# A change to a kernel

A Trainium2 kernel in Tile for eight cores. Each change is traced through the code before it is run; then its result is given, and at the end why.

## The inputs

From the reference program:

~~~python
D_MODEL = 1024
BATCH = 1
SEQ = 1024
DEPTH = 2
MEM_LEN = 256
EPS = 1e-6
Q_BLOCK = 128
A_HEADS = 8
A_QK_DIM = 64
A_V_DIM = 2 * A_QK_DIM
A_WIDTH = A_HEADS * A_V_DIM
B_WIDTH = D_MODEL // 2
CONV_W = 3
C_HEADS = 12
C_DIM = 128
C_WIDTH = C_HEADS * C_DIM
X_HEADS = 4
X_DIM = 128
X_WIDTH = X_HEADS * X_DIM
EVEN_MIX = A_WIDTH + B_WIDTH + X_WIDTH
ODD_MIX = C_WIDTH + X_WIDTH
EVEN_IN = 4 * A_WIDTH + 4 * B_WIDTH + 2 * X_WIDTH
ODD_IN = 4 * C_WIDTH + C_HEADS + 2 * X_WIDTH
kernel_name = "hybrid_diffattn_shortconv_fox_memxattn"
_drawn_inputs = setup_float32
def setup_float32(seed: int = 0) -> dict:
    key = jax.random.key(0)
    ks = jax.random.split(key, 32)
    it = iter(range(32))
    ne = (DEPTH + 1) // 2
    no = DEPTH // 2
    def nrm(shape, scale):
        return scale * jax.random.normal(ks[next(it)], shape, jnp.float32)
    def gain(shape):
        return 1.0 + 0.02 * jax.random.normal(ks[next(it)], shape, jnp.float32)
    return {
        "x": nrm((BATCH, SEQ, D_MODEL), 1.0),
        "mem": nrm((BATCH, MEM_LEN, D_MODEL), 1.0),
        "e_norm_g": gain((ne, D_MODEL)),
        "e_w_in": nrm((ne, D_MODEL, EVEN_IN), D_MODEL ** -0.5),
        "e_w_out": nrm((ne, EVEN_MIX, D_MODEL), EVEN_MIX ** -0.5),
        "e_a_q_norm_g": gain((ne, A_QK_DIM)),
        "e_a_k_norm_g": gain((ne, A_QK_DIM)),
        "e_a_lambda": nrm((ne, 4, A_QK_DIM), 0.1),
        "e_a_out_norm_g": gain((ne, A_V_DIM)),
        "e_b_conv_w": nrm((ne, CONV_W, B_WIDTH), CONV_W ** -0.5),
        "e_b_conv_b": nrm((ne, B_WIDTH), 0.02),
        "e_x_q_norm_g": gain((ne, X_DIM)),
        "e_x_k_norm_g": gain((ne, X_DIM)),
        "e_mem_norm_g": gain((ne, D_MODEL)),
        "e_w_mem_kv": nrm((ne, D_MODEL, 2 * X_WIDTH), D_MODEL ** -0.5),
        "o_norm_g": gain((no, D_MODEL)),
        "o_w_in": nrm((no, D_MODEL, ODD_IN), D_MODEL ** -0.5),
        "o_w_out": nrm((no, ODD_MIX, D_MODEL), ODD_MIX ** -0.5),
        "o_c_q_norm_g": gain((no, C_DIM)),
        "o_c_k_norm_g": gain((no, C_DIM)),
        "o_c_forget_b": 3.0 + nrm((no, C_HEADS), 0.5),
        "o_x_q_norm_g": gain((no, X_DIM)),
        "o_x_k_norm_g": gain((no, X_DIM)),
        "o_mem_norm_g": gain((no, D_MODEL)),
        "o_w_mem_kv": nrm((no, D_MODEL, 2 * X_WIDTH), D_MODEL ** -0.5),
    }
def setup_float32(seed=0):
    import zlib
    import numpy as np
    out = dict(_drawn_inputs(seed))
    spreads = {}
    factors = {'e_norm_g': 3.353,
     'e_a_q_norm_g': 8.0,
     'e_a_k_norm_g': 8.0,
     'e_a_out_norm_g': 8.0,
     'e_b_conv_b': 8.0,
     'e_x_q_norm_g': 8.0,
     'e_x_k_norm_g': 8.0,
     'e_mem_norm_g': 8.0,
     'o_norm_g': 8.0,
     'o_c_q_norm_g': 8.0,
     'o_c_k_norm_g': 8.0,
     'o_x_q_norm_g': 8.0,
     'o_x_k_norm_g': 8.0,
     'o_mem_norm_g': 8.0}
    for name, (base, spread) in spreads.items():
        noise = np.random.default_rng([zlib.crc32(name.encode()), seed]).standard_normal(out[name].shape)
        drawn = base * np.exp(spread * noise) if base else spread * noise
        out[name] = __import__('jax').numpy.asarray(drawn.astype(out[name].dtype))
    for name, factor in factors.items():
        out[name] = (out[name] * factor).astype(out[name].dtype)
    return out
def setup_inputs():
    return {k: jnp.asarray(v).astype(jnp.bfloat16) for k, v in setup_float32(0).items()}
~~~

## The kernel

This version passes the check below. Parts that the changes do not touch are left out, as marked.

~~~python
import bisect
import contextlib
import math
import concourse.bass as bass
from concourse import mybir
F32 = mybir.dt.float32
F16 = mybir.dt.float16
BF16 = mybir.dt.bfloat16
ALU = mybir.AluOpType
ACT = mybir.ActivationFunctionType
AX = mybir.AxisListType
GROUPS = [list(range(8))]
EPS = 1e-6
BIG = 1.0e30
def bc(ap, axis, n):
    a = ap.unsqueeze(axis)
    shape = list(a.shape)
    shape[axis] = n
    return a.broadcast_to(shape)
# ... lines 20 to 22 left out
class Plan:
# ... lines 24 to 30 left out
        self.slots = {}
    DEPTH = {"p": 2, "t": 2, "s": 4}
    def slot(self, tag, name):
# ... lines 34 to 43 left out
    def cells(self, ap):
        dims = list(ap.ap)
        ps, off = max(1, dims[0][0]), ap.offset
        if not isinstance(off, int):
# ... lines 48 to 55 left out
    def note(self, kind, name, args, kw):
        out = kw.get("out", args[0] if args else None)
        if out is None or not hasattr(out, "ap"):
# ... lines 59 to 61 left out
        ops = [a for a in ops if hasattr(a, "ap") and hasattr(a, "tensor")]
# ... lines 63 to 68 left out
        if kind == "P":
            d = max(0.04, n * (0.000513 if self.free["P"] > 28 else 0.00083))
# ... lines 71 to 73 left out
        elif kind == "V":
# ... lines 75 to 77 left out
            else:
                d = 0.065 + n * (0.00052 if half and "copy" in name else 0.00104)
# ... lines 80 to 133 left out
    def add(self, prio, gen, keys=(), kind=""):
        self.gens.append([prio, gen, self.end if self.gens else 0.0, list(keys), kind])
    def run(self):
        while self.gens:
            now = self.free["P"]
            best = None
            for q in self.gens:
                if any(k not in self.done for k in q[3]):
# ... lines 142 to 148 stand in the diff
            if best is None:
                raise ValueError([(q[0], [k for k in q[3] if k not in self.done]) for q in self.gens])
            q = best[1]
            self.free["P"] = max(now, best[2]) if best[2] < 1e9 else now
            self.end = best[2]
            try:
                with self.tc.high_priority() if q[1].gi_code.co_name.startswith("exch") else contextlib.nullcontext():
                    r = next(q[1])
            except StopIteration:
                self.gens.remove(q)
                continue
            LOG.append((best[2], self.free["P"], self.end, q[1].gi_code.co_name, q[0]))
            q[2] = self.end
            q[4], q[3] = (r[0], r[1:]) if isinstance(r, tuple) else (r or "", ())
# ... lines 163 to 172 left out
def kernel(tc, ins, outs):
# ... lines 174 to 182 left out
    v, s, g, pe = (Eng(plan, e, k) for e, k in ((nc.vector, "V"), (nc.scalar, "A"), (nc.gpsimd, "G"), (nc.tensor, "P")))
# ... lines 184 to 186 left out
    with contextlib.ExitStack() as st:
        cp = st.enter_context(tc.sbuf_pool(name="cp", bufs=1))
        wp = st.enter_context(tc.sbuf_pool(name="wp", bufs=1))
        w2 = st.enter_context(tc.sbuf_pool(name="w2", bufs=2))
        w3 = st.enter_context(tc.sbuf_pool(name="w3", bufs=3))
        pS = st.enter_context(tc.psum_pool(name="pS", bufs=4))
        pP = st.enter_context(tc.psum_pool(name="pP", bufs=2))
        pT = st.enter_context(tc.psum_pool(name="pT", bufs=2))
        def big(n):
            r = []
            for c in range(0, n, 512):
                t_ = pS.tile([128, 512], F32, name="big")
                plan.slot("s", t_[:].tensor.name)
# ... lines 200 to 203 left out
        def prj(dt=F32):
            t_ = pP.tile([128, 1024 if dt != F32 else 512], dt, name="prj")
            plan.slot("p", t_[:].tensor.name)
            return t_
        def tps(dt=F16):
            t_ = pT.tile([128, 1024 if dt != F32 else 512], dt, name="tps")
            plan.slot("t", t_[:].tensor.name)
            return t_
        def colload(dst, src, off, k0=0, k1=8):
            sync.dma_start(out=dst, in_=src[128 * k0:128 * k1, bass.ds(off, 128)].rearrange("(k p) c -> p k c", p=128))
        xt, memt = [None] * 8, [None] * 2
        W0c = wp.tile([128, 8, 1024], F16, name="W0c", tag="W0c")
        W0 = W0c[:, :, 0:512]
        Wc = W0c[:, :, 512:1024].rearrange("p k (b c) -> p k b c", b=4)
        Wx = wp.tile([128, 8, 256], F16, name="Wx", tag="Wx")
        Wm = [wp.tile([128, 8, 256], F16, name="Wm0", tag="Wm"), None]
        WO0 = wp.tile([128, 16, 1024], BF16, name="WO0", tag="WO")
        xs = wp.tile([128, 1024], BF16, name="xs")
        XT = wp.tile([128, 6, 1024], BF16, name="XT", tag="W1")
        W1_ = [None]
        n_x = [0]
        W1s = wp.tile([128, 8, 512], BF16, name="W1s")
        Wf = wp.tile([128, 8, 12], BF16, name="Wf")
# ... lines 227 to 230 left out
        def loadx(t):
            xt[t] = xtile(f"xt{t}")
            sync.dma_start(out=xt[t], in_=x[0, 128 * t:128 * (t + 1), :])
            plan.landed("x", t)
# ... lines 235 to 240 left out
        for i_, (nm, key) in enumerate((("ge", "e_norm_g"), ("gme", "e_mem_norm_g"), ("gmo", "o_mem_norm_g"), ("go", "o_norm_g"))):
# ... lines 242 to 247 left out
        for i_, (nm, key) in enumerate((("exq", "e_x_q_norm_g"), ("exk", "e_x_k_norm_g"), ("ocq", "o_c_q_norm_g"),
# ... lines 249 to 258 left out
        small.append(lambda: sync.dma_start(out=fb[:], in_=ins["o_c_forget_b"][0].partition_broadcast(128)))
        def some(n):
            for _ in range(n):
                if small:
                    small.pop(0)()
        v.memset(prow[:], 0.0)
        grow = cp.tile([8, 128], BF16, name="grow")
        loadx(0)
        sync.dma_start(out=grow[:], in_=ins["e_norm_g"][0].rearrange("(k p) -> k p", p=128))
# ... lines 268 to 276 stand in the diff
        for t in range(2):
            memt[t] = xtile(f"memt{t}")
            sync.dma_start(out=memt[t], in_=mem[0, 128 * t:128 * (t + 1), :])
            plan.landed("m", t)
        loadx(3)
        for b in range(2):
            colload(Wm[0][:, :, 128 * b:128 * (b + 1)].bitcast(BF16), ins["e_w_mem_kv"][0], pair_s * 128 + 512 * b)
            some(4)
        plan.landed("Wm", 0)
        some(99)
        plan.landed("prow")
        def loader():
            loadx(4)
# ... lines 290 to 293 left out
            loadx(5)
# ... lines 295 to 298 left out
            loadx(6)
            loadx(7)
# ... lines 301 to 310 left out
            plan.landed("ldo")
# ... lines 312 to 315 left out
        def load_W1(src):
            nc_off = [hA, hA + 1536, hB + 1536, hA + 3072, hB + 3072, hA + 4608]
            W1 = W1_[0] = wp.tile([128, 8, 768], BF16, name="W1", tag="W1")
# ... lines 319 to 321 left out
            for i, off in enumerate(nc_off):
                gate(W1[0:1, 0, 128 * i:128 * i + 1], src)
                colload(W1[:, :, 128 * i:128 * (i + 1)], wi1, off)
            plan.landed("W1")
        def load_W1s(src):
            for i, off in enumerate([hB, pair_s * 128 + 6156, hB + 4608, pair_s * 128 + 6668]):
                gate(W1s[0:1, 0, 128 * i:128 * i + 1], src)
                colload(W1s[:, :, 128 * i:128 * (i + 1)], wi1, off)
            plan.landed("W1s")
            Wm[1] = wp.tile([128, 8, 256], F16, name="Wm1", tag="Wm")
# ... lines 332 to 336 left out
        ones16 = cp.tile([128, 128], F16, name="ones16")
        g.memset(ones16[:], 1.0)
        id16 = cp.tile([128, 128], F16, name="id16")
        g.affine_select(out=id16[:], in_=ones16[:], compare_op=ALU.is_equal, fill=0.0, base=0,
                        pattern=[[-1, 128]], channel_multiplier=1)
        idb = cp.tile([128, 128], BF16, name="idb")
        g.tensor_copy(out=idb[:], in_=id16[:])
        nhalf = cp.tile([128, 8], F32, name="nhalf")
        g.memset(nhalf[:], -0.5)
        def rstd(dst, src, n):
            w_ = dst.shape[1]
            g.tensor_scalar(out=dst, in0=src, scalar1=1.0 / n, scalar2=EPS, op0=ALU.mult, op1=ALU.add)
            g.tensor_tensor(out=dst, in0=dst, in1=nhalf[:, 0:w_] if dst.shape[0] == 128 else nhalf[0:dst.shape[0], 0:w_], op=ALU.pow)
        uT = [wp.tile([128, 8, 514], BF16, name=f"uT{h}", tag=f"uT{h}") for h in range(2)]
        K0 = wp.tile([128, 1024], F16, name="K0")
        QKVZ = [wp.tile([128, 512], F16, name=f"qkvz{t}") for t in range(8)]
        Q0 = [[wp.tile([128, 128], F16, name=f"Q0{j}_{b}") for b in range(3)] for j in range(2)]
# ... lines 354 to 357 left out
        def rms_tok(src, dst):
            jk = w2.tile([128, 1024], BF16, name="sqj", tag="junk", bufs=1)
            ss = w3.tile([128, 1], F32, name="ss")
            s.activation(out=jk[:], in_=src, func=ACT.Square, accum_out=ss[:])
            rstd(dst, ss[:], 1024)
        v.memset(uT[0][:, :, 0:2], 0.0)
        zb = cp.tile([128, 256], BF16, name="zb")
        g.memset(zb[:], 0.0)
        cmask = cp.tile([128, 128], BF16, name="cmask")
        g.affine_select(out=cmask[:], in_=zb[:, 0:128], compare_op=ALU.is_ge, fill=BIG, base=0,
# ... lines 368 to 373 left out
        AL = wp.tile([128, 1024], F32, name="AL", tag="AL")
        g.iota(AL[:], pattern=[[1, 1024]], base=-896, channel_multiplier=0, allow_small_or_imprecise_dtypes=True)
        v.tensor_scalar(out=AL[:], in0=AL[:], scalar1=slope[:], scalar2=-1.0, op0=ALU.mult, op1=ALU.mult)
# ... lines 377 to 383 left out
        P = {}
        pcol = cp.tile([128, 64], F32, name="pcol")
        ge, gme, gmo, go = (pcol[:, 8 * i_:8 * i_ + 8] for i_ in range(4))
        def pcols(a):
            tp = tps(BF16)
            if a == 0:
                pe.transpose(tp[:, 0:8], grow[:], idb[0:8, 0:8])
                v.tensor_copy(out=pcol[:, 0:8], in_=tp[:, 0:8])
            elif a == 1:
                pe.transpose(tp[:, 0:2], qrow[:], idb[0:2, 0:2])
                v.tensor_copy(out=pcol[:, 32:34], in_=tp[:, 0:2])
            else:
                pe.transpose(tp[:, 0:64], prow[:], idb[0:64, 0:64])
                v.tensor_copy(out=pcol[:, 8:32], in_=tp[:, 8:32])
                v.tensor_copy(out=pcol[:, 34:64], in_=tp[:, 34:64])
        def prod(name, a, b, c):
            t_ = cp.tile([128, 1], F32, name=name)
            v.tensor_scalar(out=t_[:], in0=pcol[:, prows[a]:prows[a] + 1], scalar1=pcol[:, prows[b]:prows[b] + 1], scalar2=c,
                            op0=ALU.mult, op1=ALU.mult)
            return t_
        def params():
            P["gA0"] = prod("gA0", "aqg", "akg", -0.125)
# ... lines 406 to 412 left out
        def params1():
            goutf = cp.tile([128, 128], F32, name="goutf")
            v.tensor_scalar(out=goutf[:], in0=gout[:], scalar1=(1.0 - lam_init) * 0.5, scalar2=None, op0=ALU.mult)
            P["goutf"] = goutf
            lp = cp.tile([128, 2, 64], F32, name="lp")
            lam4 = lamr[:].rearrange("p (a d) -> p a d", a=4)
            v.tensor_tensor(out=lp[:], in0=lam4[:, 0:4:2, :], in1=lam4[:, 1:4:2, :], op=ALU.mult)
            ls = cp.tile([128, 2], F32, name="ls")
            v.tensor_reduce(out=ls[:], in_=lp[:], axis=AX.X, op=ALU.add)
# ... lines 422 to 427 left out
        def params2():
            P["gX0"] = prod("gX0", "exq", "exk", 128 ** -0.5)
            P["gC1"] = prod("gC1", "ocq", "ock", -(128 ** -0.5))
            P["gX1"] = prod("gX1", "oxq", "oxk", 128 ** -0.5)
            P["cwf"], P["cbf"] = pcol[:, 40:43], pcol[:, 43:44]
            xsT = wp.tile([128, 8, 128], BF16, name="xsT")
            P["xsT"] = xsT
        def resid():
            tp = tps(BF16)
            for k in range(8):
                pe.transpose(tp[:, 128 * k:128 * (k + 1)], xs[:, 128 * k:128 * (k + 1)], idb[:])
            v.tensor_copy(out=P["xsT"][:], in_=tp[:].rearrange("p (k q) -> p k q", k=8))
        def consts1():
            smask2 = cp.tile([128, 2, 256], BF16, name="smask2")
            for p_ in range(2):
                g.affine_select(out=smask2[:, p_, :], in_=zb[:], compare_op=ALU.is_ge, fill=BIG,
# ... lines 444 to 450 left out
            P["onesb"], P["idf"] = onesb, idf
# ... lines 452 to 456 left out
            P["smask"], P["onesf"], P["tri"] = smask, onesf, tri
        def fold(W, gk, k, eng):
# ... lines 459 to 461 left out
            else:
                eng.tensor_scalar(out=wk, in0=wk.bitcast(BF16), scalar1=gk[:, k:k + 1], scalar2=None, op0=ALU.mult)
        mT = wp.tile([128, 8, 256], BF16, name="mT")
        mkT = [wp.tile([128, 256], F16, name=f"mkT{l}") for l in range(2)]
        mv = [wp.tile([128, 2, 128], F16, name=f"mv{l}") for l in range(2)]
        def mem_norm(t):
            rms_tok(memt[t], rsm[:, t:t + 1])
            g.tensor_scalar(out=rsm5[:, t:t + 1], in0=rsm[:, t:t + 1], scalar1=0.5, scalar2=None, op0=ALU.mult)
            tp = prj(BF16)
            for k in range(8):
                pe.transpose(tp[:, 128 * k:128 * (k + 1)], memt[t][:, 128 * k:128 * (k + 1)], idb[:])
# ... lines 473 to 475 left out
        def mem_kv(l):
# ... lines 477 to 479 left out
            ps = prj()
            pr = ps[:].rearrange("p (t c) -> p t c", t=2)
            for t in range(2):
                for k in range(8):
                    pe.matmul(pr[:, t, :], lhsT=mT[:, k, 128 * t:128 * (t + 1)], rhs=Wm[l][:, k, :],
                              start=(k == 0), stop=(k == 7))
            ksq = w2.tile([128, 2, 128], F32, name="ksq", tag="qsq", bufs=1)
            kss = w3.tile([128, 2], F32, name="kss")
            for t in range(2):
                s.activation(out=mv[l][:, t, :], in_=pr[:, t, 128:256], func=ACT.Copy, scale=rsm5[:, t:t + 1])
                s.activation(out=ksq[:, t, :], in_=pr[:, t, 0:128], func=ACT.Square, scale=rsm[:, t:t + 1], accum_out=kss[:, t:t + 1])
            rstd(kss[:], kss[:], 128)
            g.tensor_tensor(out=kss[:], in0=kss[:], in1=rsm[:], op=ALU.mult)
            kn = w2.tile([128, 2, 128], F16, name="kn")
            v.tensor_tensor(out=kn[:], in0=pr[:, :, 0:128], in1=bc(kss[:], 2, 128), op=ALU.mult)
            yield "t"
            tp = tps()
# ... lines 497 to 500 left out
        def silu2(src, n, name, bufs=2, scale=0.5):
            th = w2.tile([128, n], F32, name="th" + name, bufs=bufs)
            s.activation(out=th[:], in_=src, func=ACT.Tanh, scale=scale)
            z = w3.tile([128, n], F32, name="z" + name, bufs=1 if name == "c" else 3 if name in "dx" else 2)
            v.scalar_tensor_tensor(out=z[:], in0=th[:], scalar=1.0, in1=src, op0=ALU.add, op1=ALU.mult)
            return z
        def softmax_rows(S, bias, name):
            nm = None
            for b, c0, c1 in S:
                nm0, nm = nm, w3.tile([128, 1], F32, name="nm" + name, bufs=4)
                v.tensor_tensor_reduce(out=b, in0=b, in1=bias[:, c0:c1], scale=1.0, scalar=nm0[:] if nm0 else 3.0e38,
                                       op0=ALU.add, op1=ALU.min, accum_out=nm[:])
            Pt = w2.tile([128, 1024], F16, name="P" + name)
            l = w3.tile([128, 2], F32, name="l" + name)
            for i, (b, c0, c1) in enumerate(S):
                s.activation(out=Pt[:, c0:c1], in_=b, func=ACT.Exp, bias=nm[:], scale=-1.0, accum_out=l[:, i:i + 1])
            rl = w3.tile([128, 1], F32, name="rl" + name)
            if len(S) == 2:
                v.tensor_tensor(out=l[:, 0:1], in0=l[:, 0:1], in1=l[:, 1:2], op=ALU.add)
            v.reciprocal(out=rl[:], in_=l[:, 0:1])
            return Pt, rl
        def exp_rows(ps, n, nm, name, w, sign=-1.0):
            Pt = w2.tile([128, w], F16, name="P" + name)
# ... lines 524 to 532 left out
        def head_norm(src, a, d, name):
            qsq = w2.tile([128, a, d], F32, name="qsq" + name, tag="qsq", bufs=1)
            s.activation(out=qsq[:], in_=src, func=ACT.Square)
            qss = w3.tile([128, a], F32, name="qss" + name)
            v.tensor_reduce(out=qss[:], in_=qsq[:], axis=AX.X, op=ALU.add)
            rstd(qss[:], qss[:], d)
            return qss
        def pv_finish(Pt, rl, nblk, vfn, gz, dst, on_act):
            tp = tps()
            for kb in range(nblk):
                pe.transpose(tp[:, 128 * kb:128 * (kb + 1)], Pt[:, 128 * kb:128 * (kb + 1)], id16[:])
            PT = w2.tile([128, 1024], F16, name="PT", bufs=2)
            if on_act:
                s.copy(out=PT[:, 0:128 * nblk], in_=tp[:, 0:128 * nblk])
# ... lines 547 to 549 left out
            o = tps(F32)
            for kb in range(nblk):
                pe.matmul(o[:, 0:128], lhsT=PT[:, 128 * kb:128 * (kb + 1)], rhs=vfn(kb), start=(kb == 0), stop=(kb == nblk - 1))
            y = w3.tile([128, 128], F16, name="y")
            v.scalar_tensor_tensor(out=y[:], in0=o[:, 0:128], scalar=rl[:], in1=gz, op0=ALU.mult, op1=ALU.mult)
            yield "t"
            y_out(y, dst)
        def y_out(y, dst):
            tp2 = tps()
            pe.transpose(tp2[:, 0:128], y[:], id16[:])
            v.tensor_copy(out=dst, in_=tp2[:, 0:128].rearrange("p (c r) -> p c r", c=4))
        ys = [[wp.tile([128, 8, 128], F16, name=f"ys{l}{h}", tag=f"ys{h}") for h in range(2)] for l in range(2)]
        h1 = [wp.tile([128, 8, 64], F32, name=f"h1{h}") for h in range(2)]
        def xattn(l, i, qT, gz):
            ps = big(256)[0][0]
            pe.matmul(ps[:, 0:256], lhsT=qT, rhs=mkT[l][:], start=True, stop=True)
            nm = rowmax(ps[:, 0:256], "x")
            Pt, rl = exp_rows(ps[:, 0:256], 256, nm, "x", 256, sign=1.0)
            yield "t"
            a = i % 2
            yield from pv_finish(Pt, rl, 2, lambda kb: mv[l][:, kb, :], gz, ys[l][i // 2][:, 4 * a:4 * a + 4, 64:96], True)
            mark("yx", l, i)
        def tile0(t):
            h, c0 = t // 4, 2 + 128 * (t % 4)
# ... lines 574 to 579 stand in the diff
            v.tensor_copy(out=uT[h][:, :, c0:c0 + 128], in_=tp[:].rearrange("p (k q) -> p k q", k=8))
            if t == 3:
                v.tensor_copy(out=uT[1][:, :, 0:2], in_=uT[0][:, :, 512:514])
            mark("uT", t)
            yield "p"
            if t == 0:
                for k in range(8):
                    fold(W0, ge, k, s if k % 2 else v)
            ps = prj()
# ... lines 589 to 596 left out
            qn = w3.tile([128, 4, 64], F16, name="qn")
            v.tensor_tensor(out=qn[:], in0=qk, in1=bc(qss[:], 2, 64), op=ALU.mult)
            yield ("t", ("par0",))
            tp = tps()
# ... lines 601 to 605 left out
            for j in range(2):
                r0 = 64 * j
                v.tensor_scalar(out=Qs[j][r0:r0 + 64, :], in0=tp[r0:r0 + 64, 0:128], scalar1=P["gA0"][r0:r0 + 64, :], scalar2=None, op0=ALU.mult)
# ... lines 609 to 612 left out
            for j in range(2):
                if j:
                    yield sk(n), ("par",)
                S = big(n)
                for b, c0, c1 in S:
                    pe.matmul(b, lhsT=Qs[j][:], rhs=K0[:, c0:c1], start=True, stop=True)
                Ps.append(softmax_rows(S, AL[:, 1024 - n:1024], f"d{j}"))
            D = []
            for j in range(2):
                d = w3.tile([128, 128], F16, name=f"diag{j}")
                v.tensor_scalar(out=d[:], in0=id16[:], scalar1=Ps[j][1][:], scalar2=P["nlam"][:] if j else None,
                                op0=ALU.mult, **(dict(op1=ALU.mult) if j else {}))
                D.append(d)
            z = silu2(A[:, 384:512], 128, "d")
            gz = w3.tile([128, 128], F32, name="gzd", bufs=2)
            g.tensor_tensor(out=gz[:], in0=z[:], in1=P["goutf"][:], op=ALU.mult)
            mark("S0", t)
            yield "t"
            AT = w2.tile([128, 1024], F16, name="PT", bufs=2)
            for q0 in range(0, t + 1, 4):
# ... lines 633 to 635 left out
                ap = tps(F32)
# ... lines 637 to 640 left out
                s.copy(out=AT[:, 128 * q0:128 * q1], in_=ap[:, 0:128 * (q1 - q0)])
            yield "t"
            o = tps(F32)
            for kb in range(t + 1):
                pe.matmul(o[:, 0:128], lhsT=AT[:, 128 * kb:128 * (kb + 1)], rhs=QKVZ[kb][:, 256:384], start=(kb == 0), stop=(kb == t))
            jk = w2.tile([128, 1024], BF16, name="osq", tag="junk", bufs=1)
            oss = w3.tile([128, 1], F32, name="oss")
            s.activation(out=jk[:, 0:128], in_=o[:, 0:128], func=ACT.Square, accum_out=oss[:])
            og = w3.tile([128, 128], F32, name="og", bufs=2)
            v.tensor_tensor(out=og[:], in0=o[:, 0:128], in1=gz[:], op=ALU.mult)
            rstd(oss[:], oss[:], 128)
            y = w3.tile([128, 128], F16, name="y")
            v.tensor_scalar(out=y[:], in0=og[:], scalar1=oss[:], scalar2=None, op0=ALU.mult)
            mark("o0", t)
# ... lines 655 to 657 left out
            mark("yd", 0, t)
        def x0(i):
# ... lines 660 to 665 left out
            ps = prj()
# ... lines 667 to 670 left out
            A = w2.tile([128, 256], F16, name="xqz")
            s.activation(out=A[:], in_=ps[:, 0:256], func=ACT.Copy, scale=rsp[:])
            jk = w2.tile([128, 1024], BF16, name="xsq", tag="junk", bufs=1)
            qss = w3.tile([128, 1], F32, name="xss")
            s.activation(out=jk[:, 0:128], in_=A[:, 0:128], func=ACT.Square, accum_out=qss[:])
            rstd(qss[:], qss[:], 128)
            z = silu2(A[:, 128:256], 128, "x")
            qn = w2.tile([128, 128], F16, name="xn")
            v.tensor_scalar(out=qn[:], in0=A[:, 0:128], scalar1=qss[:], scalar2=None, op0=ALU.mult)
            mark("px", i)
            yield "t"
            tp = tps()
            pe.transpose(tp[:, 0:128], qn[:], id16[:])
            xqT = w2.tile([128, 128], F16, name="xqT")
            s.activation(out=xqT[:], in_=tp[:, 0:128], func=ACT.Copy, scale=P["gX0"][:])
            yield "s1", ("mk", 0)
            yield from xattn(0, i, xqT[:], z[:])
        def conv(h):
# ... lines 689 to 694 left out
            def proj(b, off, n):
                ps = prj()
# ... lines 697 to 701 left out
            hl = w2.tile([128, 2, 5], BF16, name="hl")
# ... lines 703 to 705 left out
            pr = prj()
            for a in range(2):
                for o_, n_, sh, c_ in ((2, 128, 1, 0), (0, 2, 0, 126)):
                    for j in range(2):
                        pe.matmul(pr[:, 130 * a + o_:130 * a + o_ + n_],
                                  lhsT=hl[:, j, bass.ds(par_p + (2 * a + sh), 1)].broadcast_to([128, 128]),
                                  rhs=idb[:, c_:c_ + n_], start=(j == 0), stop=(j == 1))
            R = w2.tile([128, 2, 130], F32, name="Rr", bufs=1)
            s.copy(out=R[:], in_=pr[:, 0:260].rearrange("p (a q) -> p a q", a=2))
            R2 = R[:, :, 2:130]
            yield "p"
            pc = proj(1, 0, 130)
            bcs = w2.tile([128, 2, 130], F32, name="bcs", bufs=1)
            v.tensor_tensor(out=bcs[:], in0=pc, in1=R[:], op=ALU.mult)
            yield "p"
            ph = proj(0, 0, 130)
            tt = w2.tile([128, 2, 130], F32, name="tt", bufs=1)
            v.tensor_tensor(out=tt[:], in0=ph, in1=bcs[:], op=ALU.mult)
            g.tensor_tensor(out=tt[:], in0=tt[:], in1=R[:], op=ALU.mult)
            yield "p"
            cwf, cbf = P["cwf"], P["cbf"]
            c0 = w2.tile([128, 2, 128], F32, name="c0", bufs=1)
            g.tensor_scalar(out=c0[:], in0=tt[:, :, 2:130], scalar1=cwf[:, 2:3], scalar2=cbf[:], op0=ALU.mult, op1=ALU.add)
            v.scalar_tensor_tensor(out=c0[:], in0=tt[:, :, 1:129], scalar=cwf[:, 1:2], in1=c0[:], op0=ALU.mult, op1=ALU.add)
            v.scalar_tensor_tensor(out=c0[:], in0=tt[:, :, 0:128], scalar=cwf[:, 0:1], in1=c0[:], op0=ALU.mult, op1=ALU.add)
            g.tensor_tensor(out=c0[:], in0=c0[:], in1=R2, op=ALU.mult)
            pbb = proj(2, 2, 128)
            v.tensor_tensor(out=c0[:], in0=pbb, in1=c0[:], op=ALU.mult)
            yield "p"
            pbz = proj(3, 2, 128)
            zf = w2.tile([128, 2, 128], F32, name="zf", tag="bcs", bufs=1)
            v.tensor_tensor(out=zf[:], in0=pbz, in1=R2, op=ALU.mult)
            z = silu2(zf[:].rearrange("p a q -> p (a q)"), 256, "c", bufs=1)
            v.scalar_tensor_tensor(out=ys[0][h][:, :, 96:128], in0=z[:].rearrange("p (s r) -> p s r", s=8), scalar=0.5,
                                   in1=c0[:].rearrange("p a (c r) -> p (a c) r", c=4), op0=ALU.mult, op1=ALU.mult)
            mark("yc", h)
        def a2a(src, dst):
            with tc.collective(replica_groups=GROUPS, shared_outs=[dst], sems=1) as cc:
                (recv,) = cc.sems
                inc = cc.remote_dma_broadcast_einops(dst, src, remote_sem=recv, rearrange="R p S f -> S p R f")
                cc.wait_inc(recv, inc, acquire=[dst])
            plan.arrive(src, dst, 3.5)
        def allg(src, dst, pat):
            with tc.collective(replica_groups=GROUPS, shared_outs=[dst], sems=1) as cc:
                (recv,) = cc.sems
                inc = cc.remote_dma_broadcast_einops(dst, src, remote_sem=recv, repeat=pat)
                cc.wait_inc(recv, inc, acquire=[dst])
            plan.arrive(src, dst, 6.5)
        rows = [
            [[12 + j for j in range(4)], [8 + j for j in range(4)], list(range(8))],
            [[12 + j for j in range(4)], [3 * j + 1 for j in range(4)], [3 * (r // 2) + 2 * (r % 2) for r in range(8)]],
        ]
        def outproj(l, h, WO):
            rY = wp.tile([128, 8, 128], F16, name=f"rY{l}{h}", tag=f"rY{h}")
            a2a(ys[l][h][:], rY[:])
            P["rY"] = rY
            if (l, h) == (0, 0):
                load_W1(rY[0:1, 0, 0:1])
# ... lines 764 to 792 stand in the diff
                pe.matmul(pm[0:64, 0:1], lhsT=sq[:, k, :], rhs=P["onesb"][:, 0:1], start=(k == 0), stop=(k == 7))
            rs = w2.tile([64, 1], F32, name="rs")
            v.tensor_scalar(out=rs[:], in0=pm[0:64, 0:1], scalar1=1.0 / 1024, scalar2=EPS, op0=ALU.mult, op1=ALU.add)
            g.tensor_tensor(out=rs[:], in0=rs[:], in1=nhalf[0:64, 0:1], op=ALU.pow)
            yield "t"
            rb = tps(F32)
            pe.matmul(rb[:, 0:64], lhsT=rs[:].broadcast_to([64, 128]), rhs=P["idf"][:], start=True, stop=True)
            uS = w2.tile([128, 8, 64], F16, name="uS", bufs=1)
            v.tensor_tensor(out=uS[:], in0=hg[:], in1=bc(rb[:, 0:64], 1, 8), op=ALU.mult)
            uR[h] = wp.tile([128, 8, 2, 256], F16, name=f"uR{h}", tag=f"uT{h}")
            with tc.collective(replica_groups=GROUPS, shared_outs=[uR[h][:]], sems=1) as cc:
                (recv,) = cc.sems
                inc = 0
                for e in range(2):
                    inc += cc.remote_dma_broadcast_einops(uR[h][:, :, e, :].rearrange("p k (R r) -> p k R r", R=8),
                                                          uS[:, :, 32 * e:32 * e + 32], remote_sem=recv, repeat="R p k r -> S p k R r")
                cc.wait_inc(recv, inc, acquire=[uR[h][:]])
            plan.arrive(uS[:], uR[h][:], 6.5)
            if h == 0:
                load_W1s(uR[0][0:1, 0, 0, 0:1])
            else:
                load_WO1(uR[1][0:1, 0, 0, 0:1])
            mark("AG", h)
            yield
        WO1 = [None]
        K1 = wp.tile([128, 2, 1024], F16, name="K1", tag="Wx")
        QKV1 = [None] * 8
        VZ1 = [wp.tile([128, 256], F16, name=f"vz{t}") for t in range(8)]
        Bc = [wp.tile([128, 1024], F32, name=f"Bc{j}", tag=("AL", "Bc1")[j]) for j in range(2)]
        lf = wp.tile([128, 8, 2], F32, name="lf")
        pre = wp.tile([128, 8, 2], F32, name="pre")
        def load_WO1(src):
            WO1[0] = wp.tile([128, 16, 1024], BF16, name="WO1", tag="WO")
            for a in range(4):
                gate(WO1[0][0:1, 4 * a, 0:1], src)
                sync.dma_start(
                    out=WO1[0][:, 4 * a:4 * a + 4, :],
                    in_=ins["o_w_out"][0][512 * a:512 * a + 512, :].rearrange("(k p) c -> p k c", p=128))
            plan.landed("WO1")
        def gates(h):
            if h == 0:
                Wf2 = cp.tile([128, 8, 2], F16, name="Wf2")
# ... lines 835 to 838 left out
                P["Wf2"], P["fb2"] = Wf2, fb2
                v.memset(pre[:, 0, :], 0.0)
            pf = tps(F32)
            for t in range(4):
                for k in range(8):
                    pe.matmul(pf[:, 2 * t:2 * t + 2], lhsT=ut(h, t, k), rhs=P["Wf2"][:, k, :], start=(k == 0), stop=(k == 7))
            fx = w2.tile([128, 4, 2], F32, name="fx")
            v.tensor_tensor(out=fx[:], in0=pf[:, 0:8].rearrange("p (a b) -> p a b", a=4), in1=bc(P["fb2"][:], 1, 4), op=ALU.add)
            fm = w2.tile([128, 4, 2], F32, name="fm")
            v.tensor_scalar(out=fm[:], in0=fx[:], scalar1=0.0, scalar2=None, op0=ALU.min)
            fa = w2.tile([128, 4, 2], F32, name="fa")
            v.scalar_tensor_tensor(out=fa[:], in0=fm[:], scalar=2.0, in1=fx[:], op0=ALU.mult, op1=ALU.subtract)
# ... lines 851 to 853 left out
            for t in range(4 * h, min(7, 4 * h + 4)):
                v.tensor_tensor(out=pre[:, t + 1, :], in0=pre[:, t, :], in1=lf[:, t, :], op=ALU.add)
            yield "t"
            pc = tps(F32)
            pe.matmul(pc[:, 0:8], lhsT=P["tri"][:], rhs=lf[:, 4 * h:4 * h + 4, :].rearrange("p a b -> p (a b)"), start=True, stop=False)
            pe.matmul(pc[:, 0:8], lhsT=P["onesf"][:], rhs=pre[:, 4 * h:4 * h + 4, :].rearrange("p a b -> p (a b)"), start=False, stop=True)
            cum = w2.tile([128, 8], F32, name="cum")
            v.tensor_copy(out=cum[:], in_=pc[:, 0:8])
            spl = w2.tile([128, 3, 8], BF16, name="spl")
# ... lines 863 to 866 left out
            for j in range(2):
                yield ("t",) + (("S0", 7),)
                pb = tps(F32)
                for t in range(4):
                    for i in range(3):
                        pe.matmul(pb[:, 128 * t:128 * t + 128], lhsT=spl[:, i, 2 * t + j:2 * t + j + 1].broadcast_to([128, 128]),
                                  rhs=idb[:], start=(i == 0), stop=(i == 2))
                s.copy(out=Bc[j][:, 512 * h:512 * h + 512], in_=pb[:])
                mark("Bc", j, h)
        def fox(l, qT, j, nblk, mask, mlo, vfn, gz, dst):
            n = 128 * nblk
            S = big(n)
            for b, c0, c1 in S:
                pe.matmul(b, lhsT=qT, rhs=K1[:, j, c0:c1], start=True, stop=c1 <= mlo)
                if c1 > mlo:
                    pe.matmul(b[:, mlo - c0:c1 - c0], lhsT=idb[:], rhs=mask, start=False, stop=True)
            Pt, rl = softmax_rows(S, Bc[j][:, 0:n], f"d{j}")
# ... lines 884 to 887 left out
        def tile1(t):
            h = t // 4
            ps = prj()
            W1 = W1_[0]
            for k in range(8):
                pe.matmul(ps[:], lhsT=ut(h, t % 4, k), rhs=W1[:, k, 0:512], start=(k == 0), stop=(k == 7))
                if k == 3:
                    yield
            A = QKV1[t] = wp.tile([128, 512], F16, name=f"qkv1{t}", tag=f"qkvz{t}" if t > 3 else f"qkv1{t}")
            s.copy(out=A[:], in_=ps[:])
            yield "p"
            ps2 = prj()
            for k in range(8):
                pe.matmul(ps2[:, 0:256], lhsT=ut(h, t % 4, k), rhs=W1[:, k, 512:768], start=(k == 0), stop=(k == 7))
            s.activation(out=VZ1[t][:], in_=ps2[:, 0:256], func=ACT.Copy, scale=0.5)
            qk = A[:, 0:384].rearrange("p (a d) -> p a d", a=3)
            qss = head_norm(qk, 3, 128, "1")
            qn = w2.tile([128, 3, 128], F16, name="qn1")
            v.tensor_tensor(out=qn[:], in0=qk, in1=bc(qss[:], 2, 128), op=ALU.mult)
            yield ("t",) + tuple(("px", q) for q in range(4))
            tp = tps()
            for b in range(3):
                pe.transpose(tp[:, 128 * b:128 * (b + 1)], qn[:, b, :], id16[:])
            qT = w2.tile([128, 128], F16, name="qT1")
            s.activation(out=qT[:], in_=tp[:, 0:128], func=ACT.Copy, scale=P["gC1"][:])
            v.tensor_copy(out=K1[:, :, 128 * t:128 * (t + 1)], in_=tp[:, 128:384].rearrange("p (j q) -> p j q", j=2))
            mark("K1", t)
            yield (sk(128 * t + 128), ("Bc", 0, h)) + tuple(("K1", q) for q in range(t))
            a, e = (t % 4) // 2, t % 2
            yield from fox(1, qT[:], 0, t + 1, cmask[:], 128 * t, lambda kb: QKV1[kb][:, 384:512],
                           lambda: silu2(VZ1[t][:, 128:256], 128, "d", scale=1.0)[:],
                           ys[1][h][:, 4 * a:4 * a + 4, 32 * e:32 * e + 32])
            mark("yd", 1, t)
        def b1(i, prio):
            h, a = i // 2, i % 2
            ps = prj()
            for k in range(8):
                pe.matmul(ps[:], lhsT=uR[h][:, k, bass.ds(par_p, 1), 128 * a:128 * a + 128].rearrange("p a q -> p (a q)"), rhs=W1s[:, k, :], start=(k == 0), stop=(k == 7))
                if k == 3:
                    yield
            A = w2.tile([128, 512], F16, name="bqz")
            s.copy(out=A[:], in_=ps[:])
            qk = A[:, 0:256].rearrange("p (a d) -> p a d", a=2)
            qss = head_norm(qk, 2, 128, "2")
            qn = w2.tile([128, 2, 128], F16, name="qn2")
            v.tensor_tensor(out=qn[:], in0=qk, in1=bc(qss[:], 2, 128), op=ALU.mult)
            gz = silu2(A[:, 256:512], 256, "b", bufs=1)
            yield "t"
            tp = tps()
            for b in range(2):
                pe.transpose(tp[:, 128 * b:128 * (b + 1)], qn[:, b, :], id16[:])
            qT = w2.tile([128, 2, 128], F16, name="qT2")
            s.activation(out=qT[:, 0, :], in_=tp[:, 0:128], func=ACT.Copy, scale=P["gC1"][:])
            s.activation(out=qT[:, 1, :], in_=tp[:, 128:256], func=ACT.Copy, scale=P["gX1"][:])
            n = 256 * i + 256
            def foxb():
                yield from fox(1, qT[:, 0, :], 1, 2 * i + 2, P["smask"][:], 256 * i, lambda kb: VZ1[kb][:, 0:128], gz[:, 0:128],
                               ys[1][h][:, 4 * a:4 * a + 4, 96:128])
                mark("yb", i)
            plan.add(prio, foxb(), [("Bc", 1, h)] + [("K1", q) for q in range(2 * i + 2)], sk(n))
# ... lines 948 to 976 stand in the diff
            yield
        add = plan.add
        for t in range(8):
            add(t + 10 * (t // 4), tile0(t), [("x", t)] + ([("uT", t - 1)] if t else []), "p")
        add(-5, loader(), [("uT", 0)])
        add(0.1, once(par0, "par0"), [("uT", 0), ("x", 1)], "t")
        add(0.4, once(par, "par"), [("uT", 2), ("prow",)], "t")
        add(0.5, once(consts1, "con"), [("uT", 0)])
        add(0.6, mem_norm(0), [("uT", 1), ("m", 0)], "p")
        add(0.7, mem_norm(1), [("uT", 1), ("m", 1)], "p")
        add(0.8, mem_kv(0), [("mT", 0), ("mT", 1), ("par",), ("Wm", 0)])
        add(3.5, once(resid, "res"), [("xs",), ("par",)], "t")
        for i in range(4):
# ... lines 990 to 1003 stand in the diff
~~~

## The check

Each version is built for the chip and then run in the instruction-level simulator with its race detector on. The run must end, and the outputs must be finite and agree with the reference within bounds. A version can fail by a data race, a semaphore race, a deadlock, NaN or inf, wrong values, a read of memory that it has not written, or a refusal by the build. The simulator fills memory that was never written with NaN and refuses most reads of bytes that still belong to an earlier tile. Tile gives a tile its slot at its first write; tiles of one tag take their slots in the order in which the code first writes them, while other ready work may be reordered; a deadlock over slots is found when the kernel is built. The race detector takes semaphore waits and drains, with what follows from them, as order. Queue order serves between TensorE's matmuls and transposes, except in the row-tile case below; on another engine it does not order a compute instruction's write after an earlier compute instruction's read, whatever the distance. It also counts as data races, when nothing orders them, two engines on one PSUM bank and 32-partition quadrant, reads included; two matmuls from different row tiles of one tiling mode into one bank and quadrant; and two Pool instructions in which different Q7 cores both read or both write the same 16 partitions, the cores being counted from each operand's start partition. A wait on an engine's compute instruction covers its earlier compute instructions. Most reads of SBUF or PSUM bytes last written under another tensor's name are refused, padding included.

## Change 1, to the kernel above

~~~diff
--- before.py
+++ after.py
@@ -142,7 +142,7 @@
                     continue
                 slot = max([self.avail(q[4])] + [self.done[k] for k in q[3]])
                 est = max(q[2], slot)
-                sure = max(q[2] + (1.2 if q[4][:1] in ("t", "s") else 0.3), slot + 0.3)
+                sure = est - 0.4 if q[0] < 0.05 and q[0] != 0 else max(q[2] + (1.2 if q[4][:1] in ("t", "s") else 0.3), slot + 0.3)
                 rank = (0.0 if sure <= now + 0.05 else sure, q[0])
                 if best is None or rank < best[0]:
                     best = (rank, q, est)
@@ -268,9 +268,10 @@
         for k in range(0, 8, 4):
             for b in range(4):
                 colload(W0[:, k:k + 4, 128 * b:128 * (b + 1)].bitcast(BF16), wi0, pid_s * 128 + 1024 * b, k, k + 4)
+            if k == 0:
+                loadx(1)
         for r_, src_ in enumerate((aq, ak)):
             sync.dma_start(out=qrow[r_:r_ + 1, :].rearrange("p (a d) -> p a d", a=2), in_=bc(src_, 1, 2))
-        loadx(1)
         some(4)
         loadx(2)
         some(4)
@@ -574,6 +575,9 @@
             rms_tok(xt[t], rsx[:, 1 + t:2 + t])
             if t == 0:
                 pcols(0)
+                wu = tps(F32)
+                for k in range(14):
+                    pe.matmul(wu[:, 0:256], lhsT=idb[:], rhs=zb[:], start=(k == 0), stop=(k == 13))
             tp = prj(BF16)
             for k in range(8):
                 pe.transpose(tp[:, 128 * k:128 * (k + 1)], xt[t][:, 128 * k:128 * (k + 1)], idb[:])
@@ -764,29 +768,32 @@
             yield "p"
             kts = [(rY[:, 2 * j:2 * j + 2, 64 + 32 * b:96 + 32 * b], rows[l][b][j]) for b in range(2) for j in range(4)]
             kts += [(rY[:, r, 0:64], rows[l][2][r]) for r in range(8)]
-            ps = prj()
-            for m in range(8):
-                for i, (rh, row_) in enumerate(kts):
-                    pe.matmul(ps[:, 64 * m:64 * m + 64], lhsT=WO[:, row_, 128 * m:128 * m + 128], rhs=rh,
-                              start=(i == 0), stop=(i == 15))
-                if m == 3:
-                    yield
-            yield ps[:]
+            for q in range(2):
+                ps = prj()
+                for m in range(4):
+                    for i, (rh, row_) in enumerate(kts):
+                        pe.matmul(ps[:, 64 * m:64 * m + 64], lhsT=WO[:, row_, 128 * (4 * q + m):128 * (4 * q + m) + 128], rhs=rh,
+                                  start=(i == 0), stop=(i == 15))
+                yield ps[:, 0:256].rearrange("p (k q) -> p k q", k=4)
         uR = [None, None]
         def ut(h, t, k):
             return uR[h][:, k, t % 2, 128 * (t // 2):128 * (t // 2) + 128]
         def exch0(h):
-            ps = None
+            hT = h1[h]
+            sq = w2.tile([128, 8, 64], BF16, name="hsq", tag="hsq", bufs=1)
+            hg = w2.tile([128, 8, 64], F32, name="hg", tag="hg", bufs=1)
+            k0 = 0
             for ps in outproj(0, h, WO0):
-                if not hasattr(ps, "tensor"):
+                if isinstance(ps, str):
                     yield ps
-            hT = h1[h]
-            p3 = ps.rearrange("p (k q) -> p k q", k=8)
-            v.tensor_tensor(out=hT[:], in0=p3, in1=P["xsT"][:, :, 64 * h:64 * h + 64], op=ALU.add)
-            sq = w2.tile([128, 8, 64], BF16, name="hsq", tag="hsq", bufs=1)
-            s.activation(out=sq[:], in_=hT[:], func=ACT.Square)
-            hg = w2.tile([128, 8, 64], F32, name="hg", tag="hg", bufs=1)
-            v.tensor_tensor(out=hg[:], in0=hT[:], in1=bc(go, 2, 64), op=ALU.mult)
+                    continue
+                k1 = k0 + 4
+                v.tensor_tensor(out=hT[:, k0:k1], in0=ps, in1=P["xsT"][:, k0:k1, 64 * h:64 * h + 64], op=ALU.add)
+                s.activation(out=sq[:, k0:k1], in_=hT[:, k0:k1], func=ACT.Square)
+                v.tensor_tensor(out=hg[:, k0:k1], in0=hT[:, k0:k1], in1=bc(go[:, k0:k1], 2, 64), op=ALU.mult)
+                if not k0:
+                    yield "p"
+                k0 = k1
             yield "t"
             pm = tps(F32)
             for k in range(8):
@@ -948,29 +955,35 @@
             plan.add(prio + 0.2, xattn(1, i, qT[:, 1, :], gz[:, 128:256]), [("mk", 1)], "s1")
             yield
         def exch1(h):
-            ps = None
+            h2T = w2.tile([128, 8, 64], BF16, name="h2T", tag="hsq", bufs=1)
+            h2 = w2.tile([64, 1024], BF16, name="h2", bufs=1)
+            fin = wp.tile([64, 8, 1024], BF16, name=f"fin{h}", tag="W0c")
+            def finish(q):
+                tp = tps(BF16)
+                for k in range(4):
+                    pe.transpose(tp[0:64, 128 * k:128 * k + 128], h2T[:, 4 * q + k, :], idb[:])
+                c = slice(512 * q, 512 * q + 512)
+                s.copy(out=h2[:, c], in_=tp[0:64, 0:512])
+                allg(h2[:, c], fin[:, :, c], "R p f -> S p R f")
+                for a in range(2):
+                    for e in range(2):
+                        r0 = 512 * h + 256 * a + 128 * e
+                        (nc.sync if e else nc.scalar).dma_start(
+                            out=out[0, r0:r0 + 128, c].rearrange("(c r) d -> r c d", c=4),
+                            in_=fin[32 * e:32 * e + 32, 4 * a:4 * a + 4, c])
+            q = 0
             for ps in outproj(1, h, WO1[0]):
-                if not hasattr(ps, "tensor"):
+                if isinstance(ps, str):
                     yield ps
-            h2T = w2.tile([128, 8, 64], BF16, name="h2T", tag="hsq", bufs=1)
-            v.tensor_tensor(out=h2T[:], in0=ps.rearrange("p (k q) -> p k q", k=8), in1=h1[h][:], op=ALU.add)
-            yield "t"
-            tp = tps(BF16)
-            for k in range(8):
-                pe.transpose(tp[0:64, 128 * k:128 * k + 128], h2T[:, k, :], idb[:])
-            h2 = w2.tile([64, 1024], BF16, name="h2", bufs=1)
-            s.copy(out=h2[:, 0:512], in_=tp[0:64, 0:512])
-            v.tensor_copy(out=h2[:, 512:1024], in_=tp[0:64, 512:1024])
-            yield
-            fin = wp.tile([64, 8, 1024], BF16, name=f"fin{h}", tag="W0c")
-            allg(h2[:], fin[:], "R p f -> S p R f")
-            yield
-            for a in range(2):
-                for e in range(2):
-                    r0 = 512 * h + 256 * a + 128 * e
-                    (nc.sync if e else nc.scalar).dma_start(
-                        out=out[0, r0:r0 + 128, :].rearrange("(c r) d -> r c d", c=4),
-                        in_=fin[32 * e:32 * e + 32, 4 * a:4 * a + 4, :])
+                    continue
+                v.tensor_tensor(out=h2T[:, 4 * q:4 * q + 4], in0=ps, in1=h1[h][:, 4 * q:4 * q + 4], op=ALU.add)
+                if not q:
+                    yield "p"
+                else:
+                    finish(0)
+                    yield "t"
+                    finish(1)
+                q += 1
         def once(fn, key):
             fn()
             mark(key)
@@ -990,14 +1003,15 @@
             add(2 * i + 1.5 + 10 * (i // 2), x0(i), [("uT", 2 * i + 1), ("par",), ("ldx",)] + ([("Wx",)] if i else []), "p" if i else "")
         for h in range(2):
             add(2.5 + 13 * h, conv(h), [("uT", 4 * h + 3), ("Wc",) if h else ("par",), ("ldc",)], "p" if h else "")
-            add(-1 + h, exch0(h), [("yd", 0, 4 * h + t) for t in range(4)] + [("yx", 0, 2 * h), ("yx", 0, 2 * h + 1), ("yc", h), ("con",), ("res",), ("ldo",)])
+            add(-2 + h, exch0(h), [("yd", 0, 4 * h + t) for t in range(4)] + [("yx", 0, 2 * h), ("yx", 0, 2 * h + 1), ("yc", h), ("con",), ("res",), ("ldo",)])
         for h in range(2):
             add(20 + 10 * h, gates(h), [("AG", h), ("Wf",)], "t")
             for t in range(4):
-                add(20.5 + 10 * h + t, tile1(4 * h + t), [("AG", h), ("W1",)] + ([("o0", 7)] if h else []), "p")
+                add(20.5 + 10 * h + (3 - t if h else t), tile1(4 * h + t), [("AG", h), ("W1",)] + ([("o0", 7)] if h else []), "p")
             for i in range(2):
-                add(22 + 10 * h + 2 * i, b1(2 * h + i, 22.1 + 10 * h + 2 * i), [("AG", h), ("W1s",)], "p")
-            add(-1 + h, exch1(h), [("yd", 1, 4 * h + t) for t in range(4)] + [("yx", 1, 2 * h), ("yx", 1, 2 * h + 1), ("yb", 2 * h), ("yb", 2 * h + 1), ("WO1",)])
+                pr = 20.6 + 10 * h + 2 * (1 - i if h else i) + (0 if h else 1.5)
+                add(pr, b1(2 * h + i, pr + 0.1), [("AG", h), ("W1s",)], "p")
+            add(-2 + h, exch1(h), [("yd", 1, 4 * h + t) for t in range(4)] + [("yx", 1, 2 * h), ("yx", 1, 2 * h + 1), ("yb", 2 * h), ("yb", 2 * h + 1), ("WO1",)])
         add(21, mem_kv(1), [("AG", 0), ("Wm", 1)])
         with tc.manual_schedule(engines={mybir.EngineType.PE}):
             plan.run()
~~~

### Trace

**1. Hunks in order.**
- Scheduler: `sure` becomes `est - 0.4` for nonzero priorities below 0.05. It touches PE emission order only.
- Loads: `loadx(1)` moves between the two halves of the W0 load.
- `tile0(0)`: fourteen matmuls go into a new `wu = tps(F32)`, tag `tps`, pool pT with two banks.
- `outproj`: one 512-column `prj` bank becomes two tiles of 256 columns; the bare `yield` goes.
- `exch0`: the add, square and gain run in halves of four k; `sq` and `hg` are named earlier.
- `exch1`: halves, two `allg` calls per h into `fin`, out-DMAs per half.
- Priorities: exch at -2 and -1; tile1 and b1 reversed for h=1.

**2. Scheduler.** `q[0] < 0.05 and q[0] != 0` selects the loader (-5) and the exch generators (-2, -1). `tile0(0)` has priority 0 and keeps the old rule. The line `if any(k not in self.done for k in q[3])` still stands ahead of it. A guess of readiness changes, so PE may stall for data.

**3. Loads.** The tile order through `xtile` was 0, 1, 2, m0, m1, 3 and still is. The guard `if k == 0` fires once. The bytes of `xt[1]` have the same writer. `xtile` is left out, but its call sequence is the same.

**4. Warm-up.** Who writes the operands? `g.tensor_copy(out=idb[:], in_=id16[:])` and `g.memset(zb[:], 0.0)` cover all 128x128 and 128x256 elements before `tile0` is traced. The output is 256 fp32, 1 KiB of one bank. k=0 has start and k=13 has stop; one group only. Nothing reads `wu`, so its release depends only on the PE writes, and the later `tps` tile in that bank is written by PE or waits for it. The PSUM page says a first-flag matmul or a narrow transpose clears the bank's bits, so no stale sum follows. `plan.slot` is left out; how it treats an unread tile is unseen.

**5. outproj.** The first yield is `"p"`, a string. Then q=0 writes m=0..3 to columns 0..255 from `WO` columns 0..511; q=1 reads columns 512..1023. Each m group has 8 + 8 = 16 terms with `i == 15` as stop, one group after another, in disjoint columns. Within a bank, each new start clears the bits of finished groups only, which harms nothing. The view `[128,4,64]` matches 256. All yields are now strings or APs, so `isinstance(ps, str)` separates them; the bare None yield is gone.

**6. exch0.** Trip 1: k0=0, k1=4; `hT[:, 0:4]`, `xsT[:, 0:4, 64h:64h+64]`, `go[:, 0:4]` are all [128,4,64] after broadcast. It yields `"p"`. Trip 2: k0=4, k1=8; the loop then ends and `"t"` follows. All eight k of `sq` are written before the eight `pm` matmuls. The vector instructions have at most one PSUM input each. Each `prj` tile is consumed before the next yield, so the generator holds no bank while suspended.

Do early `tile()` calls change the order of tag `hsq`? The slot goes at first write, and exch0(0) comes ahead of exch0(1) by priority and keys.

**7. exch1.** At q=0 the code adds `h2T[:, 0:4]` and yields. At q=1 it adds `h2T[:, 4:8]`, then `finish(0)`, `"t"`, `finish(1)`. `finish(0)` transposes slices 0..3 into `tp[0:64, 0:512]` and copies exactly those; `finish(1)` takes slices 4..7 into `h2[:, 512:1024]`. Source [64,512] and destination [64,8,512] fit `"R p f -> S p R f"`. The second collective writes columns that the first does not touch, and each output DMA reads only columns its own `cc.wait_inc(recv, inc, acquire=[dst])` acquired. `fin` is 16 KiB per partition, as W0c is. fin1's first write waits for fin0's reads; fin0's collectives come from the lower-priority-number generator. The ACT-issued output DMA may wait for the first gather, but every core sends that gather before its wait.

**8. Reversed tile1.** For h=1 the priorities are t=7: 30.5, t=6: 31.5, t=5: 32.5, t=4: 33.5. The line `qT = w2.tile([128, 128], F16, name="qT1")` takes two slots. After its transposes, tile1(7) yields on K1 0..6, tile1(6) on K1 0..5, tile1(5) on K1 0..4. All three need K1 of tile 4. So qT7 and qT6 fill both slots, and qT5's activation waits for the fox(7) scores.

Does K1 of tile 5 hang on that? No: `v.tensor_copy(out=K1[:, :, 128 * t:128 * (t + 1)], ...)` reads `tp` on another engine and needs no qT. But `tp` of tile 5 stays held, as its ACT reader is blocked. One pT bank is left, and it can cycle through other users. Tile 4's `tp` takes it; its K1 copy runs, while its qT4 activation waits too. ACT work for tile 4's projection can be ordered ahead of the blocked activation, since they are different tags.

Then the fox(7) scores use `big`, in pS, not pT. They read qT7 and K1, free qT7, then qT5 and its bank. That sequence ends.

**9. The narrow place.** Between tile 4's transposes and the first fox scores of tile 7 or 6, both pT banks are held. If PE is given another `tps` user there, for example xattn(1,2) in `pv_finish`, that instruction waits for a bank freed only by a later PE instruction: a cycle. b1(2) at 32.6 starts ahead of tile1(4) at 33.5, so its xattn steps are near. The rank rule picks fox(7) at 30.5 over 32.8 once `sure` is near; the K1 copy's latency decides. The timing lines of Plan are left out, so this is possible, not shown.

**10. b1 reversed.** qT2 has two slots: b1(3), b1(2). Earlier holders b1(0), b1(1) need K1 0..3 and mk 1, ready well ahead of AG 1. The gate value `zb` in w3 has two slots and the same holders. foxb(3) at 30.7 waits for K1 0..7 without holding pT or pS. The h=0 order is ascending.

**11. Weighing.** No data error, unwritten read or shape fault was found. The one live risk is the slot cycle of step 9, which would be met at the build. The riskiest new access is qT1's third first write, closed if fox(7)'s `pe.matmul(b, lhsT=qT, rhs=K1[:, j, c0:c1], ...)` comes ahead of any further `tps` user, as its lower priority number favours. The forecast is a pass, with a deadlock as the main alternative.

Verdict before the run: it passes the check (chance of passing: 60 in 100).

### Result

The version deadlocked.

~~~text
concourse.bass_interp.DeadlockException: Deadlock detected!
Tile qT1_2987 (needed by I-2988, InstActivation from kernel.py::169) is waiting for a slot of tag 'qT1' (without tag= or offset=, a tile's tag is its name) of pool 'w2' (bufs=2); all of that tag's slots are held by qT1_2700, qT1_2962.
Tile zd_3205 (needed by I-3206, InstTensorScalarPtr from kernel.py::169) is waiting for a slot of tag 'zd' (without tag= or offset=, a tile's tag is its name) of pool 'w3' (bufs=3); all of that tag's slots are held by zd_3081, zd_3122, zd_3153.
If the tiles on a line above must be live at the same time, raise bufs= for their tag or give some of them another tag.
Core 0, ins I-2989, InstTensorCopy from kernel.py::169 deadlocked waiting for instruction I-2988, InstActivation from kernel.py::169 to complete in instruction I-2989
Core 0, ins I-3061, InstActivation from kernel.py::169 deadlocked waiting for instruction I-2988, InstActivation from kernel.py::169 to start in instruction I-3061
Core 0, ins I-3075, InstActivation from kernel.py::169 deadlocked
~~~

## Trying a fix

Tag `qT1` has two slots, held by qT1_2700 and qT1_2962; I-2988 needs a third. With h=1 reversed, the holders are likely tiles 7 and 6 and the waiter tile 5. I-2989 is a TensorCopy waiting for I-2988: the `K1` copy reads the bank of `tp` that the earlier `qT` activation also reads, and Tile serialises two engines on one bank. So K1 of tile 5 waits for qT5, qT5 for the scores of tile 7 or 6, and those for K1 of tile 5. Step 8 missed this edge. I-3061 is likely qT4, queued behind. The `3 - t if h` priority set it off. Tag `zd` waits downstream. All four tiles must hold `qT` together: `bufs=4`. Swapping the two reads alone would leave `tp` banks held. One `kn` slot pays for the space.

~~~diff
--- before.py
+++ after.py
@@ -492,5 +492,5 @@
             rstd(kss[:], kss[:], 128)
             g.tensor_tensor(out=kss[:], in0=kss[:], in1=rsm[:], op=ALU.mult)
-            kn = w2.tile([128, 2, 128], F16, name="kn")
+            kn = w2.tile([128, 2, 128], F16, name="kn", bufs=1)
             v.tensor_tensor(out=kn[:], in0=pr[:, :, 0:128], in1=bc(kss[:], 2, 128), op=ALU.mult)
             yield "t"
@@ -916,5 +916,5 @@
             for b in range(3):
                 pe.transpose(tp[:, 128 * b:128 * (b + 1)], qn[:, b, :], id16[:])
-            qT = w2.tile([128, 128], F16, name="qT1")
+            qT = w2.tile([128, 128], F16, name="qT1", bufs=4)
             s.activation(out=qT[:], in_=tp[:, 0:128], func=ACT.Copy, scale=P["gC1"][:])
             v.tensor_copy(out=K1[:, :, 128 * t:128 * (t + 1)], in_=tp[:, 128:384].rearrange("p (j q) -> p j q", j=2))
~~~

Four slots let every h=1 tile write `qT` and then copy `K1` before any of their scores run, so the cycle opens and each `tp` bank is released. Two more slots of 256 bytes are paid for by one 512-byte `kn` slot, whose two uses lie a layer apart. `zd` keeps three slots; its fourth write needs only the first `y`, which no longer waits for a `qT1` slot. A fault hidden in the split gathers or score banks is the main risk. Chance of passing: 72 in 100.

The patched version passed the check.

The run confirms that `qT1`, not `zd`, was the fault; the patched version was not run on a chip. The patch cures it and keeps the reversed order, at 512 bytes per partition of `qT1`. It gives up double buffering of `kn`, and no run shows that this space was needed. That swapping the two reads would not do is untested. "needs only the first `y`" rests on left-out lines of `fox`.

## Why change 1 failed

A slot goes back only after its tile's last use, so four slots are needed where four tiles must deliver K1 before any gives its slot back. The PSUM page of the Trainium skill counts simultaneous reads of one bank and quadrant as a collision, so Tile orders them. Before the change, ascending order protected the two slots: the oldest tile needs only its own K1 and that of earlier tiles.

On a chip. The build stops while the instructions are being ordered, so no program exists and nothing reaches a chip.

The trace in hindsight. Step 8 had the two full slots and the third waiter, then ruled the cycle out wrongly: "`v.tensor_copy(out=K1[:, :, 128 * t:128 * (t + 1)], ...)` reads `tp` on another engine and needs no qT." It assumed that two readers of one PSUM tile are unordered. The check itself counts reads by two engines on one bank and quadrant as a race, and the activation is traced first.

Of tile 4, "its K1 copy runs" is false for the same reason, and so "That sequence ends." is false too. Step 9 then moved the danger to the pT banks; the message names no `tps` tile, and the patched version leaves those lines as they are. Step 11's "The one live risk is the slot cycle of step 9" is false for that reason, and its closure fails as well: fox(7)'s matmul cannot come early, since it reads the K1 that the blocked copy must write. Step 9's 32.8 is also a wrong number, though nothing turns on it: xattn(1,2) is added at 32.6 + 0.1 + 0.2 = 32.9. Step 1's "It touches PE emission order only." is false too, again without bearing on the failure: `r = next(q[1])` traces a generator's instructions for every engine, and the first writes of a tag follow that order.

To carry over. When a change reorders generators so that some hold a slot until later ones deliver, count the holders against `bufs`. Then check whether the delivering instruction must wait for one that waits for that slot. Sharing the bank of one PSUM tile with an instruction traced first is enough for that, since Tile orders two engines' accesses to it, reads included.
